# A change to a kernel

A Trainium2 kernel in raw Bass. Each change is traced through the code before it is run; then its result is given, and at the end why.

## The inputs

From the reference program:

~~~python
D_MODEL = 1024
BATCH = 1
SEQ = 1024
DEPTH = 1
CHUNK = 64
Q_BLOCK = 128
DIFF_HEADS = 4
DIFF_DH = 64
DIFF_QK_W = DIFF_HEADS * 2 * DIFF_DH
DIFF_V_W = DIFF_HEADS * 2 * DIFF_DH
GLA_HEADS = 4
GLA_DK = 64
GLA_DV = 128
GLA_QK_W = GLA_HEADS * GLA_DK
GLA_V_W = GLA_HEADS * GLA_DV
GLA_RANK = 16
GLA_GATE_NORM = 16.0
IN_WIDTHS = (DIFF_QK_W, DIFF_QK_W, DIFF_V_W,
             GLA_QK_W, GLA_QK_W, GLA_V_W, GLA_V_W, GLA_RANK,
             D_MODEL, D_MODEL)
IN_WIDTH = sum(IN_WIDTHS)
N_EXPERTS = 32
TOP_K = 4
D_FF = D_MODEL
SWIGLU_LIMIT = 7.0
SWIGLU_ALPHA = 1.702
MOE_BLOCK = 128
N_MOD = 6
EPS = 1e-6
kernel_name = 'hybrid_diffattn_gla_moe_block'
_drawn_inputs = setup_inputs
def setup_inputs(seed: int = 0) -> dict:
    key = jax.random.key(seed)
    ks = jax.random.split(key, 26)
    f32 = jnp.float32
    L, D, E, F = DEPTH, D_MODEL, N_EXPERTS, D_FF
    def nrm(k, shape, scale):
        return jax.random.normal(k, shape, f32) * scale
    return {
        'x': nrm(ks[0], (BATCH, SEQ, D), 1.0),
        'c': nrm(ks[1], (BATCH, D), 1.0),
        'w_ada': nrm(ks[2], (L, D, N_MOD * D), D ** -0.5),
        'b_ada': nrm(ks[3], (L, N_MOD * D), 0.02),
        'norm1_g': 1.0 + nrm(ks[4], (L, D), 0.1),
        'w_in': nrm(ks[5], (L, D, IN_WIDTH), D ** -0.5),
        'lambda_q1': nrm(ks[6], (L, DIFF_DH), 0.1),
        'lambda_k1': nrm(ks[7], (L, DIFF_DH), 0.1),
        'lambda_q2': nrm(ks[8], (L, DIFF_DH), 0.1),
        'lambda_k2': nrm(ks[9], (L, DIFF_DH), 0.1),
        'diff_norm_g': 1.0 + nrm(ks[10], (L, 2 * DIFF_DH), 0.1),
        'w_alpha_up': nrm(ks[11], (L, GLA_RANK, GLA_QK_W), GLA_RANK ** -0.5),
        'b_alpha': nrm(ks[12], (L, GLA_QK_W), 0.1),
        'gla_norm_g': 1.0 + nrm(ks[13], (L, GLA_DV), 0.1),
        'w_branch_diff': nrm(ks[14], (L, DIFF_V_W, D), DIFF_V_W ** -0.5),
        'w_branch_gla': nrm(ks[15], (L, GLA_V_W, D), GLA_V_W ** -0.5),
        'w_out': nrm(ks[16], (L, D, D), D ** -0.5),
        'norm2_g': 1.0 + nrm(ks[17], (L, D), 0.1),
        'w_router': nrm(ks[18], (L, D, E), D ** -0.5),
        'b_router': nrm(ks[19], (L, E), 0.01),
        'w_gate_up': nrm(ks[20], (L, E, D, 2 * F), D ** -0.5),
        'b_gate_up': nrm(ks[21], (L, E, 2 * F), 0.01),
        'w_down': nrm(ks[22], (L, E, F, D), F ** -0.5),
        'b_down': nrm(ks[23], (L, E, D), 0.01),
        'final_norm_g': 1.0 + nrm(ks[24], (D,), 0.1),
    }
def setup_inputs(seed=0):
    import zlib
    import numpy as np
    out = dict(_drawn_inputs(seed))
    spreads = {}
    factors = {'lambda_q1': 125.968,
     'lambda_k2': 142.472,
     'b_gate_up': 8.0,
     'b_down': 8.0,
     'lambda_k1': 5.047}
    for name, (base, spread) in spreads.items():
        noise = np.random.default_rng([zlib.crc32(name.encode()), seed]).standard_normal(out[name].shape)
        drawn = base * np.exp(spread * noise) if base else spread * noise
        out[name] = jnp.asarray(drawn.astype(out[name].dtype))
    for name, factor in factors.items():
        out[name] = (out[name] * factor).astype(out[name].dtype)
    return out
~~~

## The kernel

This version passes the check below. Parts that the changes do not touch are left out, as marked.

~~~python
import math
from contextlib import ExitStack
import concourse.bass as bass
from concourse import mybir
F32 = mybir.dt.float32
F32R = mybir.dt.float32r
I32 = mybir.dt.int32
U32 = mybir.dt.uint32
ALU = mybir.AluOpType
ACT = mybir.ActivationFunctionType
AX = mybir.AxisListType.X
P = 128
D = 1024
SEQ = 1024
KT = D // P
NT = SEQ // P
CHUNK = 64
HEADS = 4
DH = 64
DV = 128
RANK = 16
NE = 32
TOPK = 4
FF = 1024
# ... lines 25 to 29 left out
N = 512
SLOTS = 2
GROUP = SLOTS * P
SMALL_BLOCK = P // 2
MAX_ROUNDS = 62
LIST = SEQ
NO_ROW = 8191
LIST_WORDS = 3
CH = 4
FC = FF // CH
# ... lines 40 to 43 left out
def wait_apart(eng, sem, value):
    eng.wait_ge(sem, value)
    eng.sem_inc(PASSED[0], 1)
class Count:
    def __init__(self, eng, sem, base=0):
        self.eng, self.sem, self.base, self.n = eng, sem, base, 0
    def inc(self, ins):
        self.n += 1
        return ins.then_inc(self.sem, 1)
    def wait(self):
        self.eng.wait_ge(self.sem, self.base + self.n)
    def step(self, ins):
        self.inc(ins)
# ... lines 57 to 62 stand in the diff
    return pe.matmul(out, a[1], w[0], start=False, stop=last)
def phase_modulate(nc, m):
    sem, sb = m.sem, m.scoped
    HALF = KT // 2
    TURNED = 3
    RING = 6
    C_ROWS, VEC_ROWS = KT, 2 * KT
    SMALL = C_ROWS + VEC_ROWS + KT + 2
    G_COL = C_ROWS + VEC_ROWS
    with ExitStack() as ctx:
        small = sb(ctx, "small_rows", [SMALL, P], F32)
        cols = sb(ctx, "small_columns", [P, SMALL], F32)
# ... lines 75 to 79 left out
        sq = sb(ctx, "sq0", [P, D], F32)
        st = sb(ctx, "st0", [P, 3, NT], F32)
        vec = sb(ctx, "shift_scale", [P, 2, KT], F32)
        one = sb(ctx, "one_column", [P, 1], F32)
        pt = m.psum(ctx, "pt0", [P, TURNED, SEQ])
        pv = m.psum(ctx, "pv0", [P, 2, N])
        ps = pv[:, 1, P:P + SMALL]
# ... lines 87 to 95 left out
        summed = sem("m_summed")
# ... lines 97 to 109 left out
        block = ctx.enter_context(nc.Block())
# ... lines 111 to 120 left out
        def _(sp):
            for t in range(NT):
                sp.dma_start(xt[:, t], m.x[0, t * P:(t + 1) * P, :]).then_inc(x_in[t], 16)
            w = m.w_ada.rearrange("a r (v n) -> a r v n", n=D)
            for i in range(2 * KT):
                h, k = i // KT, i % KT
                if i >= RING:
                    last = i - RING
                    pe_uses, dve_uses = counts(last + 1)
                    if on_pe(last % KT):
                        sp.wait_ge(by_pe_used, pe_uses)
                    else:
                        sp.wait_ge(part_done, dve_uses)
                sp.dma_start(piece_of(i), w[0, k * P:(k + 1) * P, 0:2, h * N:(h + 1) * N]).then_inc(wada_in[i % RING], 16)
            load_w_in(m, sp, 0, ahead_in)
            sp.wait_ge(ahead_in, 16)
# ... lines 137 to 175 left out
        def _(pool):
            pool.memset(m.ident[:], 0.0).then_inc(const_done, 1)
            pool.wait_ge(const_done, 1)
            pool.affine_select(out=m.ident[:], in_=m.ident[:], compare_op=ALU.not_equal, fill=1.0, base=0,
                               pattern=[[-1, P]], channel_multiplier=1).then_inc(const_done, 1)
            pool.memset(m.eps[:], EPS).then_inc(const_done, 1)
            pool.memset(one[:], 1.0).then_inc(const_done, 1)
# ... lines 183 to 288 left out
    sem, sb = m.sem, m.scoped
# ... lines 290 to 297 left out
        ps = m.psum(ctx, "ps1", [P, 4, N])
# ... lines 299 to 314 left out
        block = ctx.enter_context(nc.Block())
# ... lines 316 to 323 left out
        def _(pool):
            for q in range(1, CHUNKS):
                if q >= 2:
                    pool.wait_ge(lo, (q - 1) * KT)
                load_w_in(m, pool, q, raw_in[q % 2])
# ... lines 329 to 444 left out
def phase_attention(nc, m):
    sem, sb = m.sem, m.scoped
    G = 4
# ... lines 448 to 454 left out
        bias = sb(ctx, "a_bias", [P, 2, SEQ], F32)
# ... lines 456 to 461 left out
        at = sb(ctx, "a_at", [P, SEQ], F32)
        aT = sb(ctx, "a_aT", [P, SEQ], F32)
        sq = sb(ctx, "a_sq", [P, DV], F32)
        kept = sb(ctx, "a_kept", [P, 2 * NT, DV], F32)
        nrm = sb(ctx, "a_nrm", [P, 3, 2 * NT], F32)
# ... lines 467 to 475 left out
        on = at[:].rearrange("p (b j n) -> p b j n", b=2, j=G)
# ... lines 477 to 480 left out
        once_in = sem("a_once_in")
# ... lines 482 to 488 left out
        biased = sem("a_biased")
# ... lines 490 to 497 left out
        sumsq = sem("a_sumsq")
        logd = sem("a_logd")
        rstd = sem("a_rstd")
        normed = sem("a_normed")
        turned_o = sem("a_turned_o")
        hi = sem("a_hi")
        lo = sem("a_lo")
# ... lines 505 to 513 left out
        block = ctx.enter_context(nc.Block())
# ... lines 515 to 843 left out
def phase_gla(nc, m):
    sem, sb = m.sem, m.scoped
    HALF = NT // 2
# ... lines 847 to 867 left out
        sq = sb(ctx, "g_sq", [P, 2, HEADS, DV], F32)
# ... lines 869 to 871 left out
        on = sb(ctx, "g_on", [P, 2, HEADS, DV], F32)
# ... lines 873 to 878 left out
        once_in = sem("g_once_in")
# ... lines 880 to 900 left out
        gated = sem("g_gated")
        summed = sem("g_summed")
        rooted = sem("g_rooted")
# ... lines 904 to 908 left out
        block = ctx.enter_context(nc.Block())
# ... lines 910 to 1009 left out
            def step(a, ab, t, tb, more):
                if t is not None:
                    within(t, tb)
                    between(t, tb, 0)
                if a is not None:
                    turn(a, ab)
                if t is not None:
                    between(t, tb, 1)
                if a is not None:
                    score(a, ab)
                if more:
                    sums(a + 1)
# ... lines 1022 to 1062 left out
            def step(a, ab, t, tb, more):
                if a is not None:
                    copy_turned(a, ab)
                if t is not None:
                    squares(t, tb)
                if more:
                    decay_exps(a + 1, 1 - ab, t is not None)
# ... lines 1070 to 1097 left out
            def scale(a, b):
                dve.wait_ge(tile_in[b], 8 * (a - b) + 16)
                dve.wait_ge(exp_done, a + 2)
                dve.scalar_tensor_tensor(out=qs[:, b, 0], in0=qk[:, b, 0], scalar=DH ** -0.5, in1=ex[:, 0], op0=ALU.mult, op1=ALU.mult).then_inc(scaled_done, 1)
                for j in range(2):
                    dve.tensor_tensor(qs[:, b, 1 + j], qk[:, b, 1], ex[:, 1 + j], ALU.mult).then_inc(scaled_done, 1)
# ... lines 1104 to 1112 left out
            def gate(t, b):
                dve.wait_ge(squared, t + 1)
                dve.wait_ge(v_in[b], 16 * (t - b) + 32)
                dve.tensor_tensor(kept[:, t].rearrange("p (b a) n -> p a b n", a=2), pO[:, :, 0:2],
                                  gr[:, b].rearrange("p (b a n) -> p a b n", b=2, a=2), ALU.mult).then_inc(gated, 1)
# ... lines 1118 to 1129 left out
            def step(a, ab, t, tb, more):
                if a is not None:
                    scale(a, ab)
                if t is not None:
                    update(t, tb, 0)
                    update(t, tb, 1)
                if a is not None:
                    mask(a, ab)
                if t is not None:
                    gate(t, tb)
                    sum_squares(t, tb)
# ... lines 1141 to 1154 left out
    sem, sb = m.sem, m.scoped
# ... lines 1156 to 1159 left out
        gate = sb(ctx, "gate_in", [P, 2, 2, SEQ], F32)
        tmp = sb(ctx, "merge_tmp", [P, 2, N], F32)
        mg = sb(ctx, "merge_out", [P, 2, N], F32)
        ps = m.psum(ctx, "ps3", [P, 2, 2, N])
# ... lines 1164 to 1169 left out
        summed = sem("b_summed")
# ... lines 1171 to 1174 left out
        block = ctx.enter_context(nc.Block())
# ... lines 1176 to 1210 left out
        def _(act):
            act.sem_inc(unit, 4)
            def weights(q, b):
                act.wait_ge(raw_in[b], 16 * (q - b) + 32)
                act.wait_ge(unit, 2 * q + 2)
                act.activation(wH[:, b].rearrange("p k n -> p (k n)"), raw[:, b].rearrange("p j k n -> p (j k n)"), ACT.Copy).then_inc(whi, 1)
            def rest(q, b):
                act.wait_ge(gate_in[b], 16 * (q - b) + 32)
                act.activation(gate[:, b], gate[:, b], ACT.Sigmoid).then_inc(gate_on, 1)
                for half in range(2):
                    u = 2 * q + half
                    act.wait_ge(summed, u + 1)
                    act.activation(m.mTH[:, bass.ds(q, 1), half * N:(half + 1) * N].rearrange("p a n -> p (a n)"), mg[:, half], ACT.Copy).then_inc(hi, 1)
            tiles_ahead(act, weights, rest)
# ... lines 1225 to 1245 left out
        def _(pe):
            pe.sem_inc(scaled, 4)
            def body(q, b):
                pe.wait_ge(wlo, q + 3)
                for half in range(2):
                    u = 2 * q + half
                    pe.wait_ge(scaled, 2 * u + 2)
                    cols = slice(half * N, (half + 1) * N)
                    for j, (oH, oL) in enumerate(((m.aTH, m.aTL), (m.gTH, m.gTL))):
                        for k in range(HEADS):
                            kk = j * HEADS + k
                            ins = three(pe, ps[:, half, j], (wH[:, b, kk], wL[:, b, kk]), (oH[:, k, cols], oL[:, k, cols]), k == 0, k == HEADS - 1)
                    ins.then_inc(unit, 1)
            tiles(pe, body)
def routing_tiles(m, ctx, name, rank_ps=None):
    r, sb, sem = Memory(), m.scoped, m.sem
# ... lines 1262 to 1266 left out
    r.hot = sb(ctx, name + "_hot", [P, 2, TOPK, NE], F32)
    r.mask = sb(ctx, name + "_mask", [P, 2, NE], F32)
    r.rank = sb(ctx, name + "_rank", [P, NE], F32)
    r.at = sb(ctx, name + "_at", [P, TOPK, NE], F32)
    r.slot = sb(ctx, name + "_slot", [P, 2, TOPK], F32)
    r.slotu = m.slotu
    r.wc = sb(ctx, name + "_wc", [P, 2, NE], F32)
    r.ps = m.psum(ctx, name + "_ps", [P, 4, P])
# ... lines 1275 to 1306 left out
        ins = dve.tensor_tensor(m.so_far[:, t], m.so_far[:, t - 1], r.mask[:, b], ALU.add)
    else:
        ins = dve.tensor_copy(m.so_far[:, t], r.mask[:, b])
# ... lines 1310 to 1323 left out
        ins = dve.scalar_tensor_tensor(out=r.wc[:, b], in0=r.hot[:, b, k], scalar=w[:, k:k + 1], in1=r.wc[:, b], op0=ALU.mult, op1=ALU.add)
# ... lines 1325 to 1337 left out
    v.step(dve.scalar_tensor_tensor(out=r.slot[:, b], in0=r.idf[:, b, 0:TOPK], scalar=float(LIST), in1=r.slot[:, b], op0=ALU.mult, op1=ALU.add))
# ... lines 1339 to 1367 left out
    sem, sb = m.sem, m.scoped
# ... lines 1369 to 1374 left out
        x2 = sb(ctx, "o_x2", [P, 2, D], F32)
        h2 = sb(ctx, "o_h2", [P, 2, D], F32)
        h2T = sb(ctx, "o_h2T", [P, D], F32)
        sq = sb(ctx, "o_sq", [P, D], F32)
        nrm = sb(ctx, "o_nrm", [P, NT, 4], F32)
        wr = sb(ctx, "o_wr", [P, KT, NE], F32)
        br = sb(ctx, "o_br", [P, NE], F32)
        ps = m.psum(ctx, "ps4", [P, 2, D])
# ... lines 1383 to 1395 left out
        once_in = sem("o_once_in")
# ... lines 1397 to 1402 left out
        added = sem("o_added")
        sumsq = sem("o_sumsq")
        rooted = sem("o_rooted")
        rstd = sem("o_rstd")
# ... lines 1407 to 1413 left out
        block = ctx.enter_context(nc.Block())
# ... lines 1415 to 1567 left out
    sem, sb = m.sem, m.scoped
# ... lines 1569 to 1602 left out
        block = ctx.enter_context(nc.Block())
        @block.sync
        def _(sp):
            for j in range(4):
                sp.dma_start(braw[j * NE:(j + 1) * NE], m.b_gate_up[0, :, (j // 2) * FF:(j // 2 + 1) * FF]).then_inc(bias_raw, 16)
            for c in range(2):
                for half in range(2):
                    load_gu(m, sp, 0, c, c, half, m.gu_in[c][half])
                load_dn(m, sp, 0, c, c, m.dn_in[c])
            sp.wait_ge(bias_up, 1)
            for j in range(2):
                sp.dma_start(m.hidden_bias[:, j * FF:(j + 1) * FF], braw[2 * j * NE:(2 * j + 1) * NE]).then_inc(bias_kept, 16)
            sp.wait_ge(bias_kept, 32)
# ... lines 1616 to 1637 left out
        def _(act):
            act.wait_ge(r.shifted, 1)
            act.activation(r.sh[:, LAST % 2], r.sh[:, LAST % 2], ACT.Exp).then_inc(r.exped, 1)
            act.wait_ge(bias_up, 1)
            act.activation(m.bias_hl[:], braw[:], ACT.Copy).then_inc(bias_hi, 1)
            for j in range(PIECES):
                act.wait_ge(m.gu_in[0][j // 2], 16)
                gu_high(act, m, 0, j)
        @block.tensor
        def _(pe):
            rank_tokens(pe, m, r, LAST, 0)
            pe.wait_ge(r.counted, 1)
            pe.matmul(pc[0:NE, 0:1], m.so_far[:, LAST], m.ones[:, 0:1], start=True, stop=True).then_inc(filled, 1)
            pe.wait_ge(cum_in, 1)
            pe.matmul(pw[0:NE, 0:2], m.below[0:NE, 0:NE], cnt[:, 2:4], start=True, stop=True)
            pe.matmul(pw[0:NE, 2:6], m.ones[0:NE, 0:NE], cnt[:, 2:6], start=True, stop=True).then_inc(cummed, 1)
            pe.wait_ge(rows_in, 1)
            for j in range(2):
                pe.matmul(ptab[0:1, j * ROWS:(j + 1) * ROWS], m.ones[0:NE, 0:1], rv[:, j], start=True, stop=True)
            pe.matmul(pe_of[:, 0:ROWS], m.ones[0:NE, :], rv[:, 0], start=True, stop=True).then_inc(rows_out, 1)
            turn_weights(pe, m, r, LAST, 0)
# ... lines 1659 to 1755 left out
def phase_experts(nc, m):
    sem, sb = m.sem, m.scoped
    KD = FC // P
    QG = 4
    with ExitStack() as ctx:
        gu_raw, dn_raw, bias, pick = m.gu_raw, m.dn_raw, m.gu_bias, m.pick
        gu_hi, gu_lo = m.gu_hi, m.gu_lo
        dn_hi = sb(ctx, "e_dn_hi", [P, 2, KD, D], F32R)
        dn_lo = sb(ctx, "e_dn_lo", [P, 2, KD, D], F32R)
        xg, rows = m.xg, m.rows
        xT = sb(ctx, "e_xT", [P, SLOTS, KT, P], F32)
# ... lines 1767 to 1770 left out
        a_hi = sb(ctx, "e_a_hi", [P, KD, P], F32R)
        a_lo = sb(ctx, "e_a_lo", [P, KD, P], F32R)
# ... lines 1773 to 1775 left out
        ys = sb(ctx, "e_y", [P, SLOTS, D], F32)
        warm = sb(ctx, "e_warm", [P, 1], F32)
        dest = sb(ctx, "e_dest", [P, 2, SLOTS, 2], I32)
        p_gu = m.psum(ctx, "e_pgu", [P, 2, 2, FC])
        p_dn = m.psum(ctx, "e_pdn", [P, SLOTS, D])
# ... lines 1781 to 1786 left out
        dn_lo_done = sem("e_dn_lo_done")
        hidden = sem("e_hidden")
        x_half_used = sem("e_x_half_used")
        with_bias = sem("e_with_bias")
# ... lines 1791 to 1797 left out
        a_lo_done = sem("e_a_lo_done")
# ... lines 1799 to 1805 left out
        dest_kept = sem("e_dest_kept")
        y_out = sem("e_y_out")
        low_out = sem("e_low_out")
        half_scattered = sem("e_half_scattered")
# ... lines 1810 to 1817 stand in the diff
        def expert_of(eng, r):
            return entry(eng, r, 0, NE - 1)
        def rounds(eng, body):
            def count(j, least, top):
                return eng.value_load(m.rounds[0:1, j:j + 1], min_val=least, max_val=top)
            n, later, both = count(0, 2, MAX_ROUNDS), count(1, 1, MAX_ROUNDS - 1), count(2, 1, MAX_ROUNDS)
# ... lines 1824 to 1842 left out
        def kept(eng, value):
            return value if isinstance(value, int) else eng.snap(value)
        @block.sync
        def _(sp):
            def gu(e, c, b, half):
                load_gu(m, sp, e, c, b, half, gu_in[b][half])
            def dn(e, c, b):
# ... lines 1850 to 1855 stand in the diff
                wait_apart(sp, gu_lo_done, (half + 1) * QG // 2)
                gu(0, 2, 0, half)
            def body(r, U, two, final=False):
                here = expert_of(sp, r)
# ... lines 1860 to 1865 stand in the diff
                    for half in range(2):
                        wait_apart(sp, gu_lo_done, QG * q4 + QG * (c + 1) + (half + 1) * QG // 2)
                        if c == 0 or not final:
                            gu(here if c == 0 else there, (c + 3) % CH, (c + 1) % 2, half)
                        else:
                            sp.sem_inc(gu_in[(c + 1) % 2][half], 16)
                    wait_apart(sp, dn_lo_done, KD * q4 + KD * (c + 1))
                    if c < 2 or not final:
# ... lines 1874 to 1879 stand in the diff
            n = sp.value_load(m.rounds[0:1, 0:1], min_val=1, max_val=MAX_ROUNDS)
            end = sp.value_load(m.rounds[0:1, 1:2], min_val=0, max_val=MAX_ROUNDS)
            with sp.Fori(0, end) as r:
                U = sp.snap(entry(sp, r, 3, 4 * (MAX_ROUNDS * SLOTS)))
                two = entry(sp, r, 2, 1)
                with sp.If(two > 0):
# ... lines 1886 to 1888 left out
            U = sp.snap(entry(sp, end, 3, 4 * (MAX_ROUNDS * SLOTS)))
            two = entry(sp, end, 2, 1)
            with sp.If(two > 0):
                body(end, U, True, True)
# ... lines 1893 to 1903 stand in the diff
            for b in range(2):
# ... lines 1905 to 1910 stand in the diff
                at = entry(pool, r, 1, NE * LIST - P)
                load_rows(m, pool, at)
            def gather(s):
                gather_rows(pool, m, s)
            def choose(r):
                for g in range(2):
                    rows_ = slice(g * 2 * NE, (g + 1) * 2 * NE)
                    pool.tensor_copy(pick[rows_, g], m.pick_of[rows_, bass.ds(r, 1)].to_broadcast([2 * NE, P])).then_inc(picked, 1)
            def add_rows(s, part, done):
                pool.indirect_dma_start(out=m.y_sum[:, :], out_offset=bass.IndirectOffsetOnAxis(ap=dest[0:part.stop - part.start, 0, s, 0:1].bitcast(U32), axis=0),
                                        in_=ys[part, s], in_offset=None, compute_op=ALU.add).then_inc(done, 16)
            def scatter(blocks, r):
                wait_apart(pool, y_out, blocks + 2)
                add_rows(0, slice(0, P), scattered)
                wait_apart(pool, scattered, 16 * r + 16)
            def scatter_halves(blocks, halves):
                wait_apart(pool, y_out, blocks + 2)
# ... lines 1928 to 1931 left out
                pool.sem_inc(pair_ready, 16)
            pool.sem_inc(pair_ready, 16)
# ... lines 1934 to 1938 left out
            pool.tensor_copy(dest[:, 1], rows[:, :, 1:3]).then_inc(dest_kept, 1)
            wait_apart(pool, dest_kept, 1)
            fetch(1)
            def body(r, U, two, first):
                B = kept(pool, U // 4)
# ... lines 1944 to 1950 left out
                pool.tensor_copy(dest[:, 0], dest[:, 1]).then_inc(dest_kept, 1)
# ... lines 1952 to 1954 left out
                wait_apart(pool, dest_kept, 2 * r + 2)
                pool.tensor_copy(dest[:, 1], rows[:, :, 1:3]).then_inc(dest_kept, 1)
                wait_apart(pool, dest_kept, 2 * r + 3)
                fetch(r + 2)
                wait_apart(pool, pick_used, r + 1)
                choose(r + 1)
                wait_apart(pool, picked, 2 * r + 4)
# ... lines 1962 to 1969 stand in the diff
            wait_apart(pool, rows_in, 32 * n + 64)
        @block.tensor
        def _(pe):
# ... lines 1973 to 1975 left out
            pe.sem_inc(y_out, 2)
            def turn_x(r, i):
# ... lines 1978 to 1981 left out
                for k in range(4):
                    kk = 4 * (i % 2) + k
                    ins = pe.transpose(p_xt[:, k * P:(k + 1) * P], xg[:, 1 - i // 2, kk * P:(kk + 1) * P], m.ident[:])
                ins.then_inc(x_turned, 1)
            def turn_a(n):
                pe.wait_ge(activated, n + 2)
                pe.wait_ge(a_lo_done, n + 1)
# ... lines 1989 to 1991 left out
            def both(out, a, w, first, last):
                pe.matmul(out, a, w[0], start=first, stop=False)
                return pe.matmul(out, a, w[1], start=False, stop=last)
            def down(n, q, blocks, c, s):
                pe.wait_ge(a_lo_done, n + 2)
                pe.wait_ge(dn_lo_done, KD * q + KD)
                if c == 0:
                    pe.wait_ge(y_out, blocks - s)
                for half in range(2):
                    cols = slice(half * N, (half + 1) * N)
                    for k in range(KD):
                        w = (dn_hi[:, c % 2, k, cols], dn_lo[:, c % 2, k, cols])
                        begin, end = c == 0 and k == 0, c == CH - 1 and k == KD - 1
                        if s:
                            ins = both(p_dn[:, s, cols], a_hi[:, k], w, begin, end)
                        else:
                            ins = three(pe, p_dn[:, s, cols], (a_hi[:, k], a_lo[:, k]), w, begin, end)
                ins.then_inc(dn_done, 1)
            for i in range(4):
# ... lines 2011 to 2013 left out
                for k in range(4):
                    kk = 4 * half + k
                    ins = pe.transpose(p_dn[:, s, kk * P:(kk + 1) * P], xg[:, s, kk * P:(kk + 1) * P], m.ident[:])
                ins.then_inc(x_turned, 1)
            def body(r, U, two, first):
                B = kept(pe, U // 4)
                q4 = kept(pe, 4 * r)
                ahead = two or first
                for l, c, s, last, (pc, ps) in units(two):
# ... lines 2023 to 2028 left out
                    for k in range(KT):
# ... lines 2030 to 2037 left out
                        if k == KT // 2 and by_pe(two, c, s):
                            if l == 0:
                                pe.wait_ge(picked, 2 * r + 2)
                            to = TOP if s else slice(0, P)
# ... lines 2042 to 2050 left out
                        if c == CH - 1 and last and k == KT // 2 - 1:
                            ins.then_inc(x_half_used, 1)
                    ins.then_inc(hidden, 1)
                    if l or not first:
                        down(n - 1, q4 + (pc if l else -1), B + 2, pc, ps)
                    if s == 0 and c in (1, 2):
# ... lines 2057 to 2063 stand in the diff
                b = c % 2
                if j % 2 == 0:
                    act.wait_ge(gu_in[b][j // 2], 32 * r + 16 * (c // 2) + 16)
                gu_high(act, m, b, j)
            def dn_piece(r, c, j):
# ... lines 2069 to 2071 left out
                act.activation(dn_hi[:, b, j], dn_raw[:, b, j], ACT.Copy).then_inc(dn_hi_done, 1)
            def stage_x(r, i):
                count = 4 * r + i
                act.wait_ge(x_turned, count + 1)
                act.activation(xT[:, 1 - i // 2, 4 * (i % 2):4 * (i % 2) + 4].rearrange("p k n -> p (k n)"), p_xt[:], ACT.Copy).then_inc(xT_done, 1)
            def spill(n, parity):
                act.wait_ge(hidden, n + 3)
                act.wait_ge(with_bias, n + 1)
                act.activation(low[:], p_gu[BOTTOM, parity], ACT.Copy).then_inc(low_out, 1)
            def swish(n, parity, on_pe, s=0):
                if s:
                    act.wait_ge(with_bias, n + 3)
                    act.activation(sg[TOP], gb[TOP, 0], ACT.Gelu_apprx_sigmoid).then_inc(swished, 1)
                elif on_pe:
                    act.wait_ge(hidden, n + 3)
                    act.wait_ge(activated, n + 1)
                    act.activation(sg[:], p_gu[:, parity, 0], ACT.Gelu_apprx_sigmoid).then_inc(swished, 1)
# ... lines 2089 to 2108 left out
            def evacuate(n, s, done, count, kept):
                act.wait_ge(dn_done, n + 3)
                if done is not None:
                    act.wait_ge(done, count)
                act.wait_ge(dest_kept, kept)
                act.activation(ys[:, s], p_dn[:, s], ACT.Copy, scale=dest[:, 0, s, 1:2].bitcast(F32)).then_inc(y_out, 1)
# ... lines 2115 to 2153 left out
            def body(r, U, two, first):
# ... lines 2155 to 2208 left out
                        stage_x(r + 1, 2 * c - 2)
                if two:
# ... lines 2211 to 2217 stand in the diff
                b = c % 2
                dve.wait_ge(gu_hi_done, count + 1)
                gu_low(dve, m, b, j)
            def dn_piece(count, c, j):
                b = c % 2
                dve.wait_ge(dn_hi_done, count + 1)
                dve.tensor_tensor(dn_lo[:, b, j], dn_raw[:, b, j], dn_hi[:, b, j].bitcast(F32), ALU.subtract).then_inc(dn_lo_done, 1)
            def with_biases(n, c, parity, r):
                dve.wait_ge(hidden, n + 3)
                dve.wait_ge(bias_in[c % 2], r * 32 + (16 * (c // 2) + 32) if c % 2 else r * 16 + 32)
                dve.tensor_tensor(gb[:], p_gu[:, parity], bias[:, c % 2], ALU.add).then_inc(with_bias, 1)
                dve.wait_ge(with_bias, n + 3)
                dve.tensor_scalar(gb[:, 1], gb[:, 1], 1.0 - LIMIT, 1.0 + LIMIT, ALU.max, ALU.min).then_inc(up_clamped, 1)
            def with_low(n, parity):
                dve.wait_ge(low_out, n + 1)
                dve.tensor_tensor(gb[TOP], p_gu[TOP, parity], low[:], ALU.add).then_inc(with_bias, 1)
                dve.wait_ge(with_bias, n + 3)
                dve.tensor_scalar(gb[TOP, 1], gb[TOP, 1], 1.0 - LIMIT, 1.0 + LIMIT, ALU.max, ALU.min).then_inc(up_clamped, 1)
            def activate(n, parity, on_pe, s=0):
# ... lines 2237 to 2241 left out
                if on_pe:
                    dve.tensor_scalar(gb[:, 1], p_gu[:, parity, 1], 1.0 - LIMIT, 1.0 + LIMIT, ALU.max, ALU.min).then_inc(up_clamped, 1)
# ... lines 2244 to 2285 left out
            def body(r, U, two, first):
                if not (two or first):
                    return single(r, U)
                for l, c, s, last, (pc, ps) in units(two):
# ... lines 2290 to 2315 left out
                    if (c, s) == (CH - 1, 0):
                        low_x(r + 1, 0)
                        if not by_pe(two, c, s):
                            with_biases(n, c, l % 2, r)
                        low_x(r + 1, 1)
                        activate(n, l % 2, by_pe(two, c, s))
                    while todo:
# ... lines 2323 to 2403 stand in the diff
    with ExitStack() as ctx:
        m = Memory()
        m.x, m.c_, m.w_ada, m.b_ada, m.norm1_g, m.w_in = x, c, w_ada, b_ada, norm1_g, w_in
# ... lines 2407 to 2410 left out
        m.w_down, m.b_down, m.final_g, m.out = w_down, b_down, final_norm_g, out
        def dram(name, shape, dt=F32):
# ... lines 2413 to 2417 left out
        m.x2 = dram("residual", [SEQ, D])
# ... lines 2419 to 2421 left out
        m.y_sum = dram("expert_sum", [SEQ + P, D])
        PASSED[:] = [nc.alloc_semaphore("passed")]
        phase_sems = []
        def sem(name):
            phase_sems.append(nc.alloc_semaphore(name))
            return phase_sems[-1]
        def end_phase():
            nc.clear_and_free_semaphores(phase_sems)
            phase_sems.clear()
            nc.all_engine_barrier()
        m.sem = sem
        m.scoped = lambda c, name, shape, dt: c.enter_context(nc.sbuf_tensor(name, shape, dt))
        m.psum = lambda c, name, shape: c.enter_context(nc.psum_tensor(name, shape, F32))
        sb = lambda name, shape, dt: m.scoped(ctx, name, shape, dt)
        m.gate2 = sb("gate2", [P, D], F32)
        m.ident = sb("ident", [P, P], F32)
        m.eps = sb("eps", [P, 1], F32)
        m.cols = sb("norm_cols", [P, 2], F32)
        m.csil = sb("silu_c", [P, KT], F32)
        m.wcT = sb("weights_transposed", [NE, NT, P], F32)
        m.table = sb("rounds", [1, MAX_ROUNDS + 2, 4], I32)
        m.rounds = sb("round_count", [1, 6], I32)
        vectors = ExitStack()
        m.mod = m.scoped(vectors, "mod", [P, 3 * D], F32)
        with ExitStack() as merged:
            with ExitStack() as scope:
                with ExitStack() as normed:
# ... lines 2449 to 2456 left out
                    scope.enter_context(nc.sbuf_tensor("right_pad", [P, 24], F32, side="right"))
                    m.aTH = scope.enter_context(nc.sbuf_tensor("aT_hi", [P, HEADS, SEQ], F32R, side="right"))
# ... lines 2459 to 2474 left out
            def right(name, shape, dt):
                return routing.enter_context(nc.sbuf_tensor(name, shape, dt, side="right"))
# ... lines 2477 to 2482 left out
            m.ones = right("ones", [P, P], F32)
            phase_out(nc, m)
# ... lines 2485 to 2499 stand in the diff
            m.dn_in = kept[4:6]
            m.gathered = kept[6:6 + SLOTS]
            m.rows_in, m.scattered, m.gu_hi_done, m.gu_lo_done = kept[8:12]
            phase_route(nc, m)
# ... lines 2504 to 2515 stand in the diff
def laid_out(name, a):
    if name == "w_gate_up":
        a = a.reshape(1, NE, 2, KT // 2, P, 2, CH, FC).transpose(0, 1, 6, 2, 4, 3, 5, 7)
    if name == "w_down":
        a = a.reshape(1, NE, CH, FC // P, P, D).transpose(0, 1, 2, 4, 3, 5)
# ... lines 2521 to 2536 left out
~~~

## The check

Each version is built for the chip and then run in the instruction-level simulator with its race detector on. The run must end, and the outputs must be finite and agree with the reference within bounds. A version can fail by a data race, a semaphore race, a deadlock, NaN or inf, wrong values, a read of memory that it has not written, or a refusal by the build. The simulator fills memory that was never written with NaN and refuses most reads of bytes that still belong to an earlier tile. The race detector takes semaphore waits and drains, with what follows from them, as order. Queue order serves between TensorE's matmuls and transposes, except in the row-tile case below; on another engine it does not order a compute instruction's write after an earlier compute instruction's read, whatever the distance. It also counts as data races, when nothing orders them, two engines on one PSUM bank and 32-partition quadrant, reads included; two matmuls from different row tiles of one tiling mode into one bank and quadrant; and two Pool instructions in which different Q7 cores both read or both write the same 16 partitions, the cores being counted from each operand's start partition. A wait on an engine's compute instruction covers its earlier compute instructions. Most reads of SBUF or PSUM bytes last written under another tensor's name are refused, padding included.

## Change 1, to the kernel above

~~~diff
--- before.py
+++ after.py
@@ -57,6 +57,8 @@
         self.wait()
 class Memory:
     pass
+def next_offset(nc):
+    return -(-nc.sbuf_base // 32) * 32
 def three(pe, out, a, w, first, last):
     pe.matmul(out, a[0], w[0], start=first, stop=False)
     pe.matmul(out, a[0], w[1], start=False, stop=False)
@@ -1810,8 +1812,8 @@
         pair_scattered = sem("e_pair_scattered")
         pair_ready = sem("e_pair_ready")
         TOP, BOTTOM = slice(0, SMALL_BLOCK), slice(SMALL_BLOCK, P)
-        once_in = sem("e_once_in")
         scattered = m.scattered
+        ct = combine_tiles(nc, m, ctx, p_gu, p_dn, xT, ys)
         block = ctx.enter_context(nc.Block())
         def entry(eng, r, j, top):
             return eng.value_load(m.table[0:1, bass.ds(r, 1), j:j + 1].rearrange("p a b -> p (a b)"), min_val=0, max_val=top)
@@ -1850,6 +1852,14 @@
                 load_dn(m, sp, e, c, b, dn_in[b])
             def bs(e, c, b):
                 load_bias(m, sp, e, c, b, bias_in[b])
+            both = sp.value_load(m.rounds[0:1, 2:3], min_val=1, max_val=MAX_ROUNDS)
+            pairs_from = sp.value_load(m.rounds[0:1, 5:6], min_val=0, max_val=16)
+            def first_sums(r):
+                wait_apart(sp, scattered, 16 * r + 16)
+                wait_apart(sp, pair_ready, 16 * both + pairs_from)
+                sp.dma_start(ct.bd, m.b_down[0]).then_inc(ct.bd_in, 16)
+                for t in range(4):
+                    sp.dma_start(ct.y[t], m.y_sum[t * P:(t + 1) * P, :]).then_inc(ct.y_in[t], 16)
             for b in range(2):
                 sp.sem_inc(bias_in[b], 16)
             for half in range(2):
@@ -1860,6 +1870,8 @@
                 there = None if final else expert_of(sp, r + 1)
                 q4 = sp.snap(4 * r)
                 for c in range(CH):
+                    if final and not two and c == CH - 1:
+                        first_sums(r)
                     if two and c < CH - 1:
                         wait_apart(sp, with_bias, U + 2 * c + 2)
                         bs(here, c + 1, (c + 1) % 2)
@@ -1874,6 +1886,8 @@
                         dn(here if c < 2 else there, (c + 2) % CH, c % 2)
                     else:
                         sp.sem_inc(dn_in[c % 2], 16)
+                if two and final:
+                    first_sums(r)
                 if not two:
                     sp.sem_inc(bias_in[0], 16)
                     sp.sem_inc(bias_in[1], 32)
@@ -1893,11 +1907,14 @@
             with sp.Else():
                 body(end, U, False, True)
             wait_apart(sp, gu_lo_done, 16 * n + 4)
-            sp.dma_start(m.c_bd, m.b_down[0]).then_inc(once_in, 16)
-            sp.dma_start(m.c_gf, m.final_g.rearrange("(a d) -> a d", a=1).to_broadcast([P, D])).then_inc(once_in, 16)
-            for t in range(2):
-                sp.dma_start(m.c_x2[:, t], m.x2[t * P:(t + 1) * P, :]).then_inc(once_in, 16)
-            wait_apart(sp, once_in, 64)
+            for t in range(4):
+                sp.dma_start(ct.x2[t], m.x2[t * P:(t + 1) * P, :]).then_inc(ct.x2_in[t], 16)
+            units_done = sp.value_load(m.rounds[0:1, 4:5], min_val=4, max_val=4 * MAX_ROUNDS)
+            wait_apart(sp, with_bias, 4 * end + units_done + 2)
+            sp.dma_start(ct.gf, m.final_g.rearrange("(a d) -> a d", a=1).to_broadcast([P, D])).then_inc(ct.gf_in, 16)
+            for t in range(4, NT):
+                sp.dma_start(ct.y[t], m.y_sum[t * P:(t + 1) * P, :]).then_inc(ct.y_in[t], 16)
+                sp.dma_start(ct.x2[t], m.x2[t * P:(t + 1) * P, :]).then_inc(ct.x2_in[t], 16)
             for half in range(2):
                 wait_apart(sp, gu_in[0][half], 32 * n + 32)
                 wait_apart(sp, gu_in[1][half], 32 * n + 16)
@@ -1905,6 +1922,7 @@
                 wait_apart(sp, dn_in[b], 32 * n + 16)
             wait_apart(sp, bias_in[0], 16 * n + 16)
             wait_apart(sp, bias_in[1], 32 * n + 16)
+            combine_sync(sp, m, ct)
         @block.gpsimd
         def _(pool):
             def fetch(r):
@@ -1962,8 +1980,8 @@
                 if two:
                     scatter_halves(B + 1, 16 if first else pool.snap(16 * r + halves_from))
             total, n = rounds(pool, body)
-            B = pool.snap(total // 4)
-            scatter(B, n)
+            before_last = pool.value_load(m.rounds[0:1, 1:2], min_val=1, max_val=MAX_ROUNDS - 1)
+            combine_pool(pool, m, ct, dest, dn_lo_done, 4 * KD * before_last)
             both = pool.value_load(m.rounds[0:1, 2:3], min_val=1, max_val=MAX_ROUNDS)
             wait_apart(pool, gathered[0], 16 * n + 16)
             wait_apart(pool, gathered[1], 16 * both + 16)
@@ -2057,7 +2075,16 @@
                         turn_x(r + 1, 2 * c - 2 if ahead else c + 1)
             total, n = rounds(pe, body)
             turn_a(total - 1)
-            down(total - 1, 4 * n - 1, 0, CH - 1, 0)
+            pe.wait_ge(a_lo_done, total + 1)
+            pe.wait_ge(dn_lo_done, KD * (4 * n - 1) + KD)
+            for half in range(2):
+                cols = slice(half * N, (half + 1) * N)
+                for kk in range(KD):
+                    w = (dn_hi[:, 1, kk, cols], dn_lo[:, 1, kk, cols])
+                    ins = three(pe, p_dn[:, 0, cols], (a_hi[:, kk], a_lo[:, kk]), w, False, kk == KD - 1)
+                ins.then_inc(ct.last_half, 1)
+            pe.wait_ge(y_out, total // 4 + 1)
+            combine_tensor(pe, m, ct)
         @block.scalar
         def _(act):
             def gu_piece(r, c, j):
@@ -2211,7 +2238,8 @@
                     evacuate(n - 1, 1, None if first else pair_ready, 0 if first else act.snap(16 * r + doubled_from), 2 * r + 2)
             total, n = rounds(act, body)
             high_a(total - 1)
-            evacuate(total - 1, 0, scattered, 16 * n, 2 * n)
+            act.activation(warm[:], m.eps[:], ACT.Sqrt)
+            combine_scalar(act, m, ct)
         @block.vector
         def _(dve):
             def gu_piece(count, c, j):
@@ -2323,81 +2351,161 @@
                         piece()
             total, n = rounds(dve, body)
             low_a(total - 1)
-def phase_combine(nc, m):
-    sem, sb = m.sem, m.scoped
-    with ExitStack() as ctx:
-        y = sb(ctx, "c_y", [P, 2, D], F32)
-        bd, gf, x2 = m.c_bd, m.c_gf, m.c_x2
-        acc = sb(ctx, "c_acc", [P, 2, D], F32)
-        res = sb(ctx, "c_res", [P, 2, D], F32)
-        sq = sb(ctx, "c_sq", [P, D], F32)
-        nrm = sb(ctx, "c_nrm", [P, NT, 4], F32)
-        ps = m.psum(ctx, "ps7", [P, 2, D])
-        y_in = [sem(f"c_y_in{i}") for i in range(2)]
-        biased = sem("c_biased")
-        summed = sem("c_summed")
-        gated = sem("c_gated")
-        x3 = sem("c_x3")
-        sumsq = sem("c_sumsq")
-        rooted = sem("c_rooted")
-        rstd = sem("c_rstd")
-        done = sem("c_done")
-        out_done = [sem(f"c_out{i}") for i in range(2)]
-        block = ctx.enter_context(nc.Block())
-        @block.sync
-        def _(sp):
-            for t in range(NT):
-                b = t % 2
-                if t >= 2:
-                    sp.wait_ge(x3, t - 1)
-                sp.dma_start(y[:, b], m.y_sum[t * P:(t + 1) * P, :]).then_inc(y_in[b], 16)
-                if t >= 2:
-                    sp.dma_start(x2[:, b], m.x2[t * P:(t + 1) * P, :]).then_inc(y_in[b], 16)
-        @block.tensor
-        def _(pe):
-            for t in range(NT):
-                if t >= 2:
-                    pe.wait_ge(summed, t - 1)
-                for half in range(2):
-                    cols = slice(half * N, (half + 1) * N)
-                    ins = pe.matmul(ps[:, t % 2, cols], m.wcT[:, t], bd[:, cols], start=True, stop=True)
-                ins.then_inc(biased, 1)
-        @block.vector
-        def _(dve):
-            def scale(t):
-                b = t % 2
-                dve.wait_ge(rooted, t + 1)
-                dve.reciprocal(nrm[:, t, 2:3], nrm[:, t, 1:2]).then_inc(rstd, 1)
-                dve.wait_ge(rstd, t + 1)
-                if t >= 2:
-                    dve.wait_ge(out_done[b], 16 * (t // 2))
-                dve.scalar_tensor_tensor(out=res[:, b], in0=acc[:, b], scalar=nrm[:, t, 2:3], in1=gf, op0=ALU.mult, op1=ALU.mult).then_inc(done, 1)
-            for t in range(NT):
-                b = t % 2
-                dve.wait_ge(y_in[b], 32 * (t // 2) + 16)
-                dve.wait_ge(biased, t + 1)
-                if t >= 2:
-                    dve.wait_ge(done, t - 1)
-                dve.tensor_tensor(acc[:, b], y[:, b], ps[:, b], ALU.add).then_inc(summed, 1)
-                dve.wait_ge(summed, t + 1)
-                dve.tensor_tensor(acc[:, b], acc[:, b], m.gate2[:], ALU.mult).then_inc(gated, 1)
-                dve.wait_ge(gated, t + 1)
-                dve.tensor_tensor(acc[:, b], acc[:, b], x2[:, b], ALU.add).then_inc(x3, 1)
-                if t:
-                    scale(t - 1)
-            scale(NT - 1)
-        @block.scalar
-        def _(act):
-            for t in range(NT):
-                b = t % 2
-                act.wait_ge(x3, t + 1)
-                act.activation(sq[:], acc[:, b], ACT.Square, accum_out=nrm[:, t, 0:1]).then_inc(sumsq, 1)
-                act.wait_ge(sumsq, t + 1)
-                act.activation(nrm[:, t, 1:2], nrm[:, t, 0:1], ACT.Sqrt, scale=1.0 / D, bias=m.eps[:, 0:1]).then_inc(rooted, 1)
-                act.wait_ge(done, t + 1)
-                act.dma_start(m.out[0, t * P:(t + 1) * P, :], res[:, b]).then_inc(out_done[b], 16)
-            for b in range(2):
-                act.wait_ge(out_done[b], 16 * (NT // 2))
+            dve.wait_ge(scattered, 16 * n)
+            dve.wait_ge(dest_kept, 2 * n)
+            combine_vector(dve, m, ct, dest[:, 0, 0, 1:2].bitcast(F32))
+def combine_tiles(nc, m, ctx, p_gu, p_dn, junk, ys):
+    k, sem = Memory(), m.sem
+    HALF_GU, HALF_DN = KT * 2 * FC * 4, FC // P * D * 4
+    gu0, gu1 = m.raw_at, m.raw_at + HALF_GU
+    dn0, dn1 = m.raw_at + 2 * HALF_GU, m.raw_at + 2 * HALF_GU + HALF_DN
+    def over(name, shape, dt, at):
+        return nc.alloc_sbuf_tensor_at(name, shape, dt, offset=at)
+    y_early = over("c_y_early", [P, 4, D], F32, gu1)
+    y_late = over("c_y_late", [P, 4, D], F32, m.gu_hi_at)
+    x2_early = over("c_x2_early", [P, 4, D], F32, gu0)
+    x2_late = over("c_x2_late", [P, 4, D], F32, m.gu_lo_at)
+    k.y = [y_early[:, t] for t in range(4)] + [y_late[:, t] for t in range(4)]
+    k.x2 = [x2_early[:, t] for t in range(4)] + [x2_late[:, t] for t in range(4)]
+    k.bd = over("c_bias_rows", [NE, D], F32, dn0)[:]
+    k.gf = over("c_final_g", [P, D], F32, m.gu_bias_at)[:]
+    k.wc3 = over("c_weight_parts", [3 * NE, NT, P], F32R, dn0 + 4 * D)
+    k.bd3 = over("c_bias_parts", [3 * NE, D], F32R, dn1)
+    k.hot = over("c_token_rows", [P, NT, P], F32R, dn1 + 4 * D)
+    k.y_hi = over("c_y_hi", [P, D], F32R, m.gu_hi_at + HALF_GU)
+    k.y_lo = over("c_y_lo", [P, D], F32R, m.gu_hi_at + HALF_GU + 4 * D)
+    k.placei = m.scoped(ctx, "c_place", [P, P], I32)
+    k.place = k.placei[:].bitcast(F32)
+    k.to = m.scoped(ctx, "c_to", [P, 1], F32)
+    k.nrm = m.scoped(ctx, "c_nrm", [P, NT, 4], F32)
+    k.last = ys[:, 0]
+    k.junk = junk[:, 0].rearrange("p k n -> p (k n)")
+    k.ps = [p_gu[:].rearrange("p b g n -> p (b g n)"), p_dn[:, 1], p_dn[:, 0]]
+    k.y_in = [sem(f"c_y_in{i}") for i in range(NT)]
+    k.x2_in = [sem(f"c_x2_in{i}") for i in range(NT)]
+    k.bd_in = sem("c_bd_in")
+    k.gf_in = sem("c_gf_in")
+    k.pooled = sem("c_pooled")
+    k.hot_done = sem("c_hot_done")
+    k.bd_done = sem("c_bd_done")
+    k.last_half = sem("c_last_half")
+    k.last_gated = sem("c_last_gated")
+    k.last_hi = sem("c_last_hi")
+    k.last_lo = sem("c_last_lo")
+    k.gated = sem("c_gated")
+    k.added = sem("c_added")
+    k.x3 = sem("c_x3")
+    k.sumsq = sem("c_sumsq")
+    k.rooted = sem("c_rooted")
+    k.rstd = sem("c_rstd")
+    k.done = sem("c_done")
+    k.out_done = sem("c_out_done")
+    return k
+def combine_sync(sp, m, k):
+    for t in range(NT):
+        sp.wait_ge(k.done, t + 1)
+        sp.dma_start(m.out[0, t * P:(t + 1) * P, :], k.y[t]).then_inc(k.out_done, 16)
+    sp.wait_ge(k.out_done, 16 * NT)
+def combine_pool(pool, m, k, dest, dn_lo_done, dn_before):
+    c = Count(pool, k.pooled)
+    wc = m.wcT[:].rearrange("p t n -> p (t n)")
+    parts = [k.wc3[j * NE:(j + 1) * NE].rearrange("p t n -> p (t n)") for j in range(3)]
+    c.step(pool.iota(k.placei[:], [[1, P]], base=0, channel_multiplier=0))
+    c.step(pool.tensor_copy(k.to[:], dest[:, 0, 0, 0:1]))
+    wait_apart(pool, dn_lo_done, dn_before + 3 * FC // P)
+    c.step(pool.tensor_copy(parts[0], wc))
+    c.step(pool.tensor_copy(parts[2], wc))
+    c.step(pool.tensor_copy(k.place, k.placei[:]))
+    c.step(pool.tensor_tensor(parts[1], wc, parts[0].bitcast(F32), ALU.subtract))
+    wait_apart(pool, k.bd_in, 16)
+    c.step(pool.tensor_tensor(k.bd, k.bd, m.gate2[0:NE], ALU.mult))
+    wait_apart(pool, dn_lo_done, dn_before + 4 * FC // P)
+    c.step(pool.tensor_copy(k.bd3[0:NE], k.bd))
+    c.step(pool.tensor_copy(k.bd3[NE:2 * NE], k.bd))
+    pool.tensor_tensor(k.bd3[2 * NE:3 * NE], k.bd, k.bd3[0:NE].bitcast(F32), ALU.subtract).then_inc(k.bd_done, 1)
+    pool.wait_ge(k.bd_done, 1)
+    for t in range(NT):
+        pool.tensor_scalar(k.hot[:, t], k.place, float(t * P), k.to[:, 0:1], ALU.add, ALU.is_equal).then_inc(k.hot_done, 1)
+def combine_tensor(pe, m, k):
+    def residual(t):
+        pe.wait_ge(k.x2_in[t], 16)
+        if t == 2:
+            pe.wait_ge(k.last_gated, 2)
+        if t >= 3:
+            pe.wait_ge(k.x3, t - 2)
+        for half in range(2):
+            cols = slice(half * N, (half + 1) * N)
+            pe.matmul(k.ps[t % 3][:, cols], m.ident[:], k.x2[t][:, cols], start=True, stop=False)
+    def bias(t):
+        pe.wait_ge(k.bd_done, 1)
+        for half in range(2):
+            cols = slice(half * N, (half + 1) * N)
+            pe.matmul(k.ps[t % 3][:, cols], k.wc3[:, t], k.bd3[:, cols], start=False, stop=False)
+    def last_block(t):
+        pe.wait_ge(k.hot_done, t + 1)
+        for half in range(2):
+            cols = slice(half * N, (half + 1) * N)
+            pe.wait_ge(k.last_hi, half + 1)
+            pe.matmul(k.ps[t % 3][:, cols], k.hot[:, t], k.y_hi[:, cols], start=False, stop=False)
+            pe.wait_ge(k.last_lo, half + 1)
+            ins = pe.matmul(k.ps[t % 3][:, cols], k.hot[:, t], k.y_lo[:, cols], start=False, stop=True)
+        ins.then_inc(k.added, 1)
+    for t in range(2):
+        residual(t)
+        bias(t)
+    for t in range(2):
+        last_block(t)
+    for t in range(2, NT):
+        residual(t)
+        bias(t)
+        last_block(t)
+def combine_scalar(act, m, k):
+    for half in range(2):
+        cols = slice(half * N, (half + 1) * N)
+        act.wait_ge(k.last_gated, half + 1)
+        act.activation(k.y_hi[:, cols], k.last[:, cols], ACT.Copy).then_inc(k.last_hi, 1)
+    for t in range(NT):
+        act.wait_ge(k.x3, t + 1)
+        act.activation(k.junk, k.y[t], ACT.Square, accum_out=k.nrm[:, t, 0:1]).then_inc(k.sumsq, 1)
+        act.wait_ge(k.sumsq, t + 1)
+        act.activation(k.nrm[:, t, 1:2], k.nrm[:, t, 0:1], ACT.Sqrt, scale=1.0 / D, bias=m.eps[:, 0:1]).then_inc(k.rooted, 1)
+def combine_vector(dve, m, k, weight):
+    def gate(t):
+        dve.wait_ge(k.y_in[t], 16)
+        dve.tensor_tensor(k.y[t], k.y[t], m.gate2[:], ALU.mult).then_inc(k.gated, 1)
+    def last_gate(half):
+        cols = slice(half * N, (half + 1) * N)
+        dve.wait_ge(k.last_half, half + 1)
+        dve.scalar_tensor_tensor(out=k.last[:, cols], in0=k.ps[2][:, cols], scalar=weight, in1=m.gate2[:, cols], op0=ALU.mult, op1=ALU.mult).then_inc(k.last_gated, 1)
+    def last_low(half):
+        cols = slice(half * N, (half + 1) * N)
+        dve.wait_ge(k.last_hi, half + 1)
+        dve.tensor_tensor(k.y_lo[:, cols], k.last[:, cols], k.y_hi[:, cols].bitcast(F32), ALU.subtract).then_inc(k.last_lo, 1)
+    def add(t):
+        dve.wait_ge(k.gated, t + 1)
+        dve.wait_ge(k.added, t + 1)
+        dve.tensor_tensor(k.y[t], k.y[t], k.ps[t % 3], ALU.add).then_inc(k.x3, 1)
+    def scale(t):
+        dve.wait_ge(k.rooted, t + 1)
+        dve.reciprocal(k.nrm[:, t, 2:3], k.nrm[:, t, 1:2]).then_inc(k.rstd, 1)
+        dve.wait_ge(k.rstd, t + 1)
+        if t == 0:
+            dve.wait_ge(k.gf_in, 16)
+        dve.scalar_tensor_tensor(out=k.y[t], in0=k.y[t], scalar=k.nrm[:, t, 2:3], in1=k.gf, op0=ALU.mult, op1=ALU.mult).then_inc(k.done, 1)
+    gate(0)
+    last_gate(0)
+    gate(1)
+    last_gate(1)
+    last_low(0)
+    last_low(1)
+    gate(2)
+    for t in range(NT):
+        add(t)
+        if t + 3 < NT:
+            gate(t + 3)
+        if t:
+            scale(t - 1)
+    scale(NT - 1)
 def build(nc, x, c, w_ada, b_ada, norm1_g, w_in, lambda_q1, lambda_k1, lambda_q2, lambda_k2, diff_norm_g, w_alpha_up, b_alpha,
           gla_norm_g, w_branch_diff, w_branch_gla, w_out, norm2_g, w_router, b_router, w_gate_up, b_gate_up, w_down, b_down,
           final_norm_g, out):
@@ -2485,15 +2593,19 @@
             end_phase()
         vectors.close()
         with ExitStack() as raw:
+            m.raw_at = next_offset(nc)
             m.gu_raw = m.scoped(raw, "gu_raw", [P, 2, KT, 2, FC], F32)
             m.dn_raw = m.scoped(raw, "dn_raw", [P, 2, FC // P, D], F32)
+            m.gu_bias_at = next_offset(nc)
             m.gu_bias = m.scoped(raw, "gu_bias", [P, 2, 2, FC], F32)
             m.bias_hl = m.scoped(raw, "bias_hi_lo", [P, FF], F32R)
             m.pick_of = m.scoped(raw, "round_expert", [P, 64], F32)
             m.pick = m.scoped(raw, "picked_rows", [P, 2, P], F32R)
             m.xg = m.scoped(raw, "e_xg", [P, SLOTS, D], F32)
             m.rows = m.scoped(raw, "e_rows", [P, SLOTS, LIST_WORDS], I32)
+            m.gu_hi_at = next_offset(nc)
             m.gu_hi = m.scoped(raw, "e_gu_hi", [P, 2, KT, 2 * FC], F32R)
+            m.gu_lo_at = next_offset(nc)
             m.gu_lo = m.scoped(raw, "e_gu_lo", [P, 2, KT, 2 * FC], F32R)
             kept = [nc.alloc_semaphore(f"e_kept{i}") for i in range(12)]
             m.gu_in = [kept[0:2], kept[2:4]]
@@ -2504,12 +2616,7 @@
             end_phase()
             phase_sems.extend(kept)
             routing.close()
-            flat = m.gu_raw[:].rearrange("p b k g n -> p (b k g n)")
-            m.c_bd, m.c_gf = flat[0:NE, 0:D], flat[:, D:2 * D]
-            m.c_x2 = flat[:, 2 * D:4 * D].rearrange("p (t n) -> p t n", t=2)
             phase_experts(nc, m)
-            end_phase()
-            phase_combine(nc, m)
 _INS = ["x", "c", "w_ada", "b_ada", "norm1_g", "w_in", "lambda_q1", "lambda_k1", "lambda_q2", "lambda_k2", "diff_norm_g",
         "w_alpha_up", "b_alpha", "gla_norm_g", "w_branch_diff", "w_branch_gla", "w_out", "norm2_g", "w_router", "b_router",
         "w_gate_up", "b_gate_up", "w_down", "b_down", "final_norm_g"]
~~~

### Trace

1. The hunks, in order.
- `next_offset`: `nc.sbuf_base` rounded up to 32.
- `once_in` goes; `combine_tiles` lays new tensors over `gu_raw`, `dn_raw`, `gu_bias`, `gu_hi`, `gu_lo`, and takes `p_gu`, `p_dn[:, 1]`, `p_dn[:, 0]` as `k.ps`.
- SP: `first_sums` loads `ct.bd` and `ct.y[0:4]` in the final round; the tail loads `ct.x2`, `ct.gf`, `ct.y[4:8]`, then `combine_sync`.
- Pool: the last `scatter(B, n)` becomes `combine_pool`.
- PE: the last `down` is split by half on `last_half`; `combine_tensor` follows.
- ACT: the last `evacuate` goes; a warm `Sqrt` and `combine_scalar` come.
- DVE: two waits and `combine_vector`.
- `phase_combine` goes; `build` records four offsets.

2. Overlay bytes per partition. `HALF_GU` = 8·2·256·4 = 16384 and `HALF_DN` = 2·1024·4 = 8192.
- `x2_early` fills `gu_raw[:, 0]` and `y_early` fills `gu_raw[:, 1]`, 16384 each.
- `bd` (4096) and `wc3` (8·128·4 = 4096) fill `dn_raw[:, 0]`; `bd3` and `hot` fill `dn_raw[:, 1]`.
- `gf` takes 4096 = all of `gu_bias` (2·2·256·4).
- `y_late` fills `gu_hi[:, 0]`; `y_hi`, `y_lo` take 8192 of `gu_hi[:, 1]`; `x2_late` fills `gu_lo[:, 0]`.
Every overlay fits its host. New space is 512 + 4 + 128 bytes. Each new name is written under that name (DMA, Pool, ACT or DVE) before its first read. PSUM: `p_gu` is 1024 floats, two banks; each matmul writes 512 columns.

3. `first_sums`, final round r = n−1, `not two`, top of c = 3. Is `gu_raw[:, 1]` free? The c = 2 trip waited `gu_lo_done >= QG*q4 + 12 + 4` = 16r+16, which is every low piece of this round's four chunks by the loop's numbering. In the final round no later `gu` load targets slot 1, since c ≥ 1 takes `sem_inc`. `bd` lies over `dn_raw[:, 0]`, last holding chunk 2; c = 2 waited `dn_lo_done >= KD*q4 + 6`. That closes both overlays on SP. Whether ACT and DVE still read the raw slots for a prefetch of round n is decided in lines left out; the tail wait `gu_lo_done >= 16*n + 4` shows four such pieces, and c·QG numbering puts them on chunk 0, slot 0. `x2_early` is loaded after that wait.

4. `y_sum` reads. `wait_apart(sp, scattered, 16*r + 16)` asks for 16n. The removed scatter waited `16*n + 16`, and the removed `evacuate` waited `scattered >= 16*n`, so 16n is the count before the last scatter and is reachable. `m.rounds[0, 5]` and `[0, 4]` are filled in lines left out; the tile is `[1, 6]`, so both indices are in bounds.

5. Pool, first instructions. `iota` writes `placei` on 128 partitions, `tensor_copy(k.to, dest[:, 0, 0, 0:1])` follows, each closed by `c.step`, which increments and waits. `wc3` lies over `dn_raw[:, 0]`. With `dn_before` = 8(n−1), the wait is 8(n−1)+6, matching SP's c = 2 value. `bd3` and `hot` wait 8n, after the chunk-3 subtractions. `parts[2]` writes partitions 64 to 95 from `wc` on 0 to 31; the steps before and after wait on `pooled`, so different cores reading the same partitions are ordered. The tail loop reads `place` and `to` on identical partitions in all eight instructions, behind `pool.wait_ge(k.bd_done, 1)`, and writes disjoint `hot[:, t]`. No Q7 conflict is left.

6. Pool operand legality. `pool.tensor_tensor(parts[1], wc, parts[0].bitcast(F32))` has both inputs at partition 0 and the output at 32. The `bd3[64:96]` subtraction has both inputs at 0. The Trainium skill (VectorE: DVE Perf Modes) states that the back end refuses unequal start partitions of the SBUF inputs; these are equal. `placei` is I32 and `place` is its F32 view, copied in place element by element at the same width. `tensor_scalar(k.hot, k.place, t*P, k.to, add, is_equal)` mixes an immediate and one F32 pointer scalar into an F32R output; whether Pool accepts that form the Trainium skill does not say, so it stays open.

7. PE tail. `pe.wait_ge(y_out, total // 4 + 1)` guards the first writes to `p_dn[:, 1]` (tile 1). `y_out` starts at 2, and the removed scatter waited B+2 after the last `evacuate`. Does B+1 then omit one? With B = total//4 blocks, B−1 evacuations give 2+(B−1) = B+1 before the last, if `scatter`'s `blocks + 2` counts all B; that agrees: B+2 after all. The wait is reachable and covers every remaining ACT read of `p_dn`. `p_gu` (tile 0): PE waited `a_lo_done >= total + 1`, downstream of `activate` and `swish`, its last readers.

8. PSUM rotation. Tile t uses `k.ps[t % 3]`. `p_dn[:, 0]` half 0 is read by `last_gate(0)` after `last_half >= 1` while PE writes half 1, a different bank. Tile 2 waits `last_gated >= 2`. Tile 3 waits `x3 >= 1`, tile 5 `x3 >= 3`, tile 7 `x3 >= 5`, each the `add` of t−3. Tiles 0 and 1 keep groups open in separate banks, each with its own `start=True`. The `bias` matmul contracts over 96 partitions from 0, the others over 128 from 0; all begin at row 0, so no second row tile appears.

9. `k.last` = `ys[:, 0]`. DVE waits `scattered >= 16*n` and `dest_kept >= 2*n`, the two waits of the removed `evacuate`. `y_hi` and `y_lo` overwrite `gu_hi[:, 1]`, read by chunk-3 matmuls; ACT waits `last_gated`, which follows `last_half`, a later PE instruction. DVE's read of `gu_hi[:, 1]` in `gu_low` precedes that through PE's use of `gu_lo`. `junk` overwrites `xT[:, 0]` after `x3`, which follows all PE and DVE expert work. Successive `Square` writes are split by `sumsq`.

10. Late loads. `y_late` and `x2_late` overwrite slot 0 of `gu_hi` and `gu_lo`, written by the round-n prefetch pieces; `gu_lo_done >= 16*n + 4` orders those. PE's chunk-2 reads and DVE's `bias` reads are ordered by `with_bias >= 4*end + units_done + 2`, whose value comes from lines left out.

11. DVE chain. `gate(t)` waits `y_in[t]`; `add(t)` waits `gated >= t+1` and `added >= t+1`; gates are issued 0 to 7 in order. `scale(t)` writes `y[t]` after `rooted >= t+1`, which follows `Square` and `add(t)`. `last_low` waits `last_hi`, downstream of `last_gated`. No cycle: `last_block(0)` needs `last_lo`, issued before `add(0)`; `add(t)` precedes `scale(t−1)`. SP stores after `done >= t+1` and waits `out_done >= 128`.

12. Values. Bias: hi·hi + lo·hi + hi·lo, with `bd` times `gate2` on Pool. Output = y_sum·gate2 + x2 + bias + hot·(weight·last·gate2), as before. `hot[p, t, j]` = 1 where t·128+j equals `dest[p]`; spare rows ≥ 1024 match nothing. Padding rows of `last` were already finite or scattered to spare rows; a NaN there would spread through 0·NaN in the matmul, and the gather lines are left out.

13. Weighing. No printed line shows a certain fault. The open points: build acceptance of the Pool F32R `is_equal` and partition-shifted outputs; the unseen `rounds[4]`, `rounds[5]` values; padding rows in step 12. The riskiest new access is the `y_late` load over `gu_hi[:, 0]`, closed by `wait_apart(sp, gu_lo_done, 16 * n + 4)` and the `with_bias` wait. The forecast is a pass, with moderate confidence.

Verdict before the run: it passes the check (chance of passing: 57 in 100).

### Result

The version passed the check. It also gave the right result on a Trainium2 chip.

## Why change 1 passed

A near version failed with a data race:

~~~text
RaceCondition: Serialization hazard (Pool instruction with Q7 core 4 writing SBUF partitions 64-79 then Pool instruction with Q7 core 0 writing SBUF partitions 64-79): the earlier instruction is Pool instruction #517 and engine Pool is only synchronized with Pool instructions through #515 when the current instruction issues; two Q7 cores both reading, or both writing, the same 16 SBUF partitions at the same time can corrupt data and hang the Pool engine (seen on trn2 hardware). Make the Pool engine wait for the earlier instruction's completion before it issues the current one.
Earlier instruction:
[cut]
~~~

From that version to this one (the hunks that bear on the fault; one other is left out):

~~~diff
--- before.py
+++ after.py
@@ -2406,22 +2407,22 @@
         sp.dma_start(m.out[0, t * P:(t + 1) * P, :], k.y[t]).then_inc(k.out_done, 16)
     sp.wait_ge(k.out_done, 16 * NT)
-def combine_pool(pool, m, k, dest, dn_lo_done, dn_count):
+def combine_pool(pool, m, k, dest, dn_lo_done, dn_before):
     c = Count(pool, k.pooled)
     wc = m.wcT[:].rearrange("p t n -> p (t n)")
     parts = [k.wc3[j * NE:(j + 1) * NE].rearrange("p t n -> p (t n)") for j in range(3)]
-    c.inc(pool.iota(k.placei[:], [[1, P]], base=0, channel_multiplier=0))
-    c.inc(pool.tensor_copy(k.to[:], dest[:, 0, 0, 0:1]))
-    wait_apart(pool, dn_lo_done, dn_count - 2)
-    c.inc(pool.tensor_copy(parts[0], wc))
-    c.inc(pool.tensor_copy(parts[2], wc))
-    c.wait()
-    c.inc(pool.tensor_copy(k.place, k.placei[:]))
+    c.step(pool.iota(k.placei[:], [[1, P]], base=0, channel_multiplier=0))
+    c.step(pool.tensor_copy(k.to[:], dest[:, 0, 0, 0:1]))
+    wait_apart(pool, dn_lo_done, dn_before + 3 * FC // P)
+    c.step(pool.tensor_copy(parts[0], wc))
+    c.step(pool.tensor_copy(parts[2], wc))
+    c.step(pool.tensor_copy(k.place, k.placei[:]))
     c.step(pool.tensor_tensor(parts[1], wc, parts[0].bitcast(F32), ALU.subtract))
     wait_apart(pool, k.bd_in, 16)
     c.step(pool.tensor_tensor(k.bd, k.bd, m.gate2[0:NE], ALU.mult))
-    wait_apart(pool, dn_lo_done, dn_count)
-    c.inc(pool.tensor_copy(k.bd3[0:NE], k.bd))
+    wait_apart(pool, dn_lo_done, dn_before + 4 * FC // P)
+    c.step(pool.tensor_copy(k.bd3[0:NE], k.bd))
     c.step(pool.tensor_copy(k.bd3[NE:2 * NE], k.bd))
     pool.tensor_tensor(k.bd3[2 * NE:3 * NE], k.bd, k.bd3[0:NE].bitcast(F32), ALU.subtract).then_inc(k.bd_done, 1)
+    pool.wait_ge(k.bd_done, 1)
     for t in range(NT):
         pool.tensor_scalar(k.hot[:, t], k.place, float(t * P), k.to[:, 0:1], ALU.add, ALU.is_equal).then_inc(k.hot_done, 1)
~~~

The weak spot is `combine_pool`, where outputs starting at partition 32 or 64 (`parts[1]`, `parts[2]`, the last two `k.bd3` slices) alternate with 128-partition writes.

The rule comes from the message and the check: two Pool instructions in which different Q7 cores both write, or both read, the same 16 partitions need a completion wait, even on different tensors. Cores are counted from each operand's start partition.

In the near version, `iota` and the copy into `k.to` used `c.inc`, which does not wait. Both write partitions 64-79 with core 4. `pool.tensor_copy(parts[2], wc)` starts at 64, so core 0 writes 64-79. Between them stood a `dn_lo_done` wait, which evidently did not cover them: the message reports Pool synchronized only through #515. The pair is likely the `k.to` copy (#517) and the `parts[2]` copy; the message text is cut.

Here each is a `c.step`, which increments `pooled` and waits. `pool.wait_ge(k.bd_done, 1)` closes the reverse case, `k.bd3[2 * NE:3 * NE]` (core 0) followed by `k.hot` (core 4); its removal alone is not run. The near version on a chip is not run.

The trace in hindsight. The forecast was right. Step 5 decided it, citing `c.step` and the `bd_done` wait, but it gave the wrong direction: "different cores reading the same partitions". The `parts[2]` copy reads `wc` from partition 0 with the same cores as its neighbours. The hazard is on its write, core 0 against core 4 on partitions 64-79. Step 9 speaks of "the two waits of the removed `evacuate`"; its body has a third, `act.wait_ge(dn_done, n + 3)`, whose place `last_half` takes. The remaining counts recompute correctly.

Step 13 named the `y_late` load as riskiest; the near version broke on the Pool sequence.

Steps 3, 4, 10 and 12 rested on left-out lines. The pass settles, for these inputs, the Pool `is_equal` form, the partition-shifted outputs, the `m.rounds` values and the padding rows.

To carry over. When a Pool sequence mixes operands with different start partitions, work out for each instruction and every earlier one that no wait or drain covers which core writes and which core reads each 16-partition group, counted from the operand's start. Where both write or both read and the cores differ, look for a Pool wait from which the earlier instruction's completion follows, or an explicit drain, even when the tensors are unrelated.
